# A change to a kernel

A Trainium2 kernel in raw Bass. Each change is traced through the code before it is run; then its result is given, and at the end why.

## The inputs

From the reference program:

~~~python
D_MODEL = 1024
BATCH = 1
SEQ = 512
DEPTH = 2
N_MIXERS = 2
N_NSA_LAYERS = (DEPTH + 1) // 2
N_RG_LAYERS = DEPTH // 2
EPS = 1e-6
NSA_HEADS = 16
NSA_GROUPS = 4
NSA_HPG = NSA_HEADS // NSA_GROUPS
HEAD_DIM = 64
CMP_STRIDE = 16
CMP_BLOCK = 2 * CMP_STRIDE
CMP_HIDDEN = 256
SEL_BLOCK = 64
SEL_TOP_N = 8
WINDOW = 512
Q_BLOCK = 128
N_BRANCH = 3
Q_DIM = NSA_HEADS * HEAD_DIM
KV_DIM = NSA_GROUPS * HEAD_DIM
NSA_IN = Q_DIM + 6 * KV_DIM + N_BRANCH * NSA_HEADS
RNN_WIDTH = 1408
RNN_BLOCKS = 16
RNN_BLOCK_W = RNN_WIDTH // RNN_BLOCKS
CONV_WIDTH = 4
RG_C = 8.0
FFN_HIDDEN = ((8 * D_MODEL // 3 + 255) // 256) * 256
N_ATTN_LAYERS = (DEPTH + 1) // 2
N_RWKV_LAYERS = DEPTH // 2
DA_HEADS = 8
DA_HEAD_DIM = D_MODEL // (2 * DA_HEADS)
DA_QBLOCK = 128
RMS_EPS = 1e-5
RW_HEAD = 64
RW_HEADS = D_MODEL // RW_HEAD
RW_DECAY_LORA = max(32, int(round(1.8 * D_MODEL ** 0.5 / 32)) * 32)
RW_AAA_LORA = max(32, int(round(1.8 * D_MODEL ** 0.5 / 32)) * 32)
RW_GN_EPS = 64e-5
def setup_inputs(seed=0):
    out = dict(first_inputs(seed))
    for name, value in second_inputs(seed + 1).items():
        if name != "x":
            out[name + "_2"] = value
    return out
def setup_inputs(seed=0):
    import zlib
    import numpy as np
    out = dict(_drawn_inputs(seed))
    spreads = {}
    factors = {'nsa_cmp_pos': 3.14,
     'nsa_q_gain': 5.862,
     'nsa_k_gain': 5.378,
     'rg_b_a': 8.0,
     'rg_b_x': 8.0,
     'attn_subln_g_2': 6.655,
     'rw_w1_2': 8.0,
     'rw_w2_2': 8.0,
     'rw_a0_2': 5.053,
     'rw_k_k_2': 7.627,
     'rw_k_a_2': 5.778,
     'rw_lnx_g_2': 21.73,
     'rw_lnx_b_2': 25.229,
     'moe_rg_b_2': 4.776,
     'moe_re_b_2': 6.945}
    for name, (base, spread) in spreads.items():
        noise = np.random.default_rng([zlib.crc32(name.encode()), seed]).standard_normal(out[name].shape)
        drawn = base * np.exp(spread * noise) if base else spread * noise
        out[name] = __import__('jax').numpy.asarray(drawn.astype(out[name].dtype))
    for name, factor in factors.items():
        out[name] = (out[name] * factor).astype(out[name].dtype)
    return out
~~~

## The kernel

This version passes the check below. Parts that the changes do not touch are left out, as marked.

~~~python
import math
from contextlib import ExitStack
import concourse.bass as bass
from concourse import mybir
F32 = mybir.dt.float32
F32R = mybir.dt.float32r
BF16 = mybir.dt.bfloat16
I32 = mybir.dt.int32
U32 = mybir.dt.uint32
P = 128
SEQ = 512
D = 1024
KD = D // P
# ... lines 14 to 16 left out
RNN = 1408
RB = 16
RW = RNN // RB
KR = RNN // P
# ... lines 21 to 28 left out
        self.eng, self.sem, self.n, self.base = eng, sem, 0, None
    def link(self, ins):
        self.n += 1
        ins.then_inc(self.sem, 1)
        self.eng.wait_ge(self.sem, self.n if self.base is None else self.base + self.n)
        return ins
# ... lines 35 to 62 left out
class EarlyWeights:
    def __init__(self, B, name, st, kt, cols, loads, tile=None, head=0, second=False, side="left"):
        self.B, self.head = B, head
# ... lines 66 to 73 left out
        if head:
            self.hi = st.enter_context(B.nc.sbuf_tensor(name + "_h0", [P, head, cols], F32R, side=side))
            self.lo = st.enter_context(B.nc.sbuf_tensor(name + "_l0", [P, head, cols], F32R, side=side))
# ... lines 77 to 83 left out
    def load(self, sp):
        for dst, src in self.loads:
            sp.dma_start(dst, src).then_inc(self.loaded, 16)
        if self.second is not None:
            for dst, src in self.second_loads:
                sp.dma_start(dst, src).then_inc(self.second_loaded, 16)
def dense(B, name, n, tiles, kt, kp, width, loads, x, act_body=None, dve_body=None, unrolled=False, xhi=None, xlo=None, is_split=False, pool_body=None, dve_head=None, norm=None, early=None, sp_tail=None, slots=None, coming=None):
    nc, ACT, ALU = B.nc, B.ACT, B.ALU
    with ExitStack() as st:
# ... lines 93 to 95 left out
        whi = st.enter_context(nc.sbuf_tensor(name + "_whi", [kp, 2, kt, tiles * width], F32R))
        wlo = st.enter_context(nc.sbuf_tensor(name + "_wlo", [kp, 2, kt, tiles * width], F32R))
# ... lines 98 to 101 left out
        ps = st.enter_context(nc.psum_tensor(name + "_ps", [P, 2 * tiles, SEQ], F32))
# ... lines 103 to 117 left out
        def _(sp):
            def load(i, slot, r):
                if early and is_first(i) or ahead and is_second(i):
                    return
                if not first(i):
                    sp.wait_ge(lo_done, i - 1)
                for dst, src in loads(slots[slot], i):
                    sp.dma_start(dst, src).then_inc(w_loaded[slot], 16)
# ... lines 126 to 135 left out
        def _(pe):
            def products(i, slot, r):
# ... lines 138 to 147 left out
                for o, k in order:
# ... lines 149 to 153 left out
                    high, low = whi[:, slot, k, cols], wlo[:, slot, k, cols]
                    if is_first(i) and k < head:
                        high, low = early.hi[:, k, cols], early.lo[:, k, cols]
# ... lines 157 to 210 left out
        def _(dve):
# ... lines 212 to 246 left out
            def split():
                if norm:
                    norm.ready_to_scale(dve)
                    for k in range(kt + 1):
                        if k < kt:
                            norm.scale(dve, k)
                        if k:
                            dve.wait_ge(x_hi_done, k)
                            norm.remainder(k - 1, xlo[:, k - 1], xhi[:, k - 1]).then_inc(x_split, 1)
# ... lines 256 to 262 left out
        last = B.nc.tensor.matmul(out[c * 32:(c + 1) * 32, 0:P], B.ones_d[:, 0:32], src[:, c * P:(c + 1) * P], start=(k == 0), stop=(k == KD - 1))
# ... lines 264 to 266 left out
        last = B.nc.tensor.matmul(out[:, c * P:(c + 1) * P], B.ident[:, 32 * c:32 * c + 1].broadcast_to([P, P]), rows, start=True, stop=True)
    return last
class RmsModulate:
    def __init__(self, B, name, st, gain, layer, part, scaled, rstd, summed_early=False):
        nc = B.nc
        self.summed_early = summed_early
        self.B, self.gain, self.layer, self.part, self.t, self.rstd = B, gain, layer, part, scaled, rstd
        self.coef = st.enter_context(nc.sbuf_tensor(name + "_coef", [P, KD], F32))
        self.ps = st.enter_context(nc.psum_tensor(name + "_ps", [P, SEQ], F32))
# ... lines 276 to 280 left out
    def square(self, act):
        B = self.B
        for k in self.on_act:
            B.nc.scalar.activation(self.t[:, k], B.xT[:, k], B.ACT.Square).then_inc(self.act_squared, 1)
    def square_rest(self, dve):
        B = self.B
# ... lines 287 to 289 left out
        B = self.B
# ... lines 291 to 301 left out
        B = self.B
# ... lines 303 to 305 left out
        B = self.B
# ... lines 307 to 309 left out
        B, ALU = self.B, self.B.ALU
        B.nc.vector.scalar_tensor_tensor(out=self.coef[:], in0=B.modT[:, self.layer, self.part + 1], scalar=1.0,
                                         in1=B.cols(self.gain, self.layer * KD, KD), op0=ALU.add, op1=ALU.mult).then_inc(self.coef_ready, 1)
# ... lines 313 to 319 left out
        B, ALU = self.B, self.B.ALU
        B.nc.vector.scalar_tensor_tensor(out=self.t[:, k], in0=B.xT[:, k], scalar=self.coef[:, k:k + 1], in1=self.ps[:],
                                         op0=ALU.mult, op1=ALU.mult).then_inc(self.scaled, 1)
    def remainder(self, k, xlo, xhi):
        B, ALU = self.B, self.B.ALU
        return B.nc.vector.scalar_tensor_tensor(out=xlo, in0=self.t[:, k], scalar=B.modT[:, self.layer, self.part, k:k + 1],
                                                in1=xhi.bitcast(F32), op0=ALU.add, op1=ALU.subtract)
def constants(B, norm, early):
    nc, A = B.nc, B.A
    ACT, ALU = B.ACT, B.ALU
    with ExitStack() as st:
        ps = st.enter_context(nc.psum_tensor("c_ps", [P, 7, 512], F32))
# ... lines 332 to 340 left out
        B.cmp_mask = st.enter_context(nc.sbuf_tensor("c_cmp_mask", [P, TC, 32], F32))
        B.router_loaded = nc.alloc_semaphore("router_loaded")
        B.ahead_loaded = [nc.alloc_semaphore(f"ahead_loaded{u}") for u in range(AHEAD)]
        B.y_dram = nc.dram_tensor("expert_rows", (ROOM * BLK, D), F32, kind="Internal").ap()
        pool_chain, turned, taken, masks_zero = B.sem("c_pool_chain"), B.sem("c_turned"), B.sem("c_taken"), B.sem("c_masks_zero")
        block = st.enter_context(nc.Block())
        B.vec = {}
# ... lines 348 to 368 left out
        def _(dve):
# ... lines 370 to 378 left out
            for u in range(4):
                dve.wait_ge(turned, u + 1)
                for q in range(2):
                    nc.vector.tensor_copy(B.xT[:, 2 * u + q], ps[:, (2 * u + q) % 4]).then_inc(taken, 1)
# ... lines 383 to 394 left out
        def _(act):
# ... lines 396 to 401 left out
            act.wait_ge(taken, KD)
# ... lines 403 to 434 left out
        def _(pe):
            pe.wait_ge(x_loaded, 16)
            pe.wait_ge(pool_chain, 2)
            for u in range(4):
                if u >= 2:
                    pe.wait_ge(taken, 2 * (u - 1))
# ... lines 441 to 464 left out
            pe.wait_ge(taken, KD)
# ... lines 466 to 469 left out
def add_mixed(B, layer, part, tiles=2):
# ... lines 471 to 477 left out
def ffn(B, layer, next_weights=None):
# ... lines 479 to 482 left out
    with ExitStack() as st:
# ... lines 484 to 492 left out
        early = EarlyWeights(B, f"ffn{layer}_out", st, KF, P, out_loads, out_first, head=KD)
        with ExitStack() as s2:
# ... lines 495 to 497 left out
            gated = s2.enter_context(nc.sbuf_tensor(f"ffn{layer}_silu", [P, 2, SEQ], F32))
# ... lines 499 to 503 left out
            def product(dve, i, slot, ps):
                nc.vector.tensor_tensor(h[:, slot], gated[:, slot], ps[:, 1], ALU.mult).then_inc(h_chain, 1)
                dve.wait_ge(h_chain, i * 2 + 1)
                row = lambda T: T[:, bass.ds(i, 1)].rearrange("p o t -> p (o t)")
                nc.vector.tensor_copy(row(hhi), h[:, slot]).then_inc(h_chain, 1)
# ... lines 509 to 518 left out
def nsa(B):
# ... lines 520 to 531 left out
    with ExitStack() as st:
# ... lines 533 to 540 left out
        early = EarlyWeights(B, "nsa_in", x_scope, KD, 2 * P, loads, head=7)
# ... lines 542 to 561 left out
        with ExitStack() as s2:
            whi_g = s2.enter_context(nc.sbuf_tensor("cp_whi_g", [P, KD, 48], F32R))
            wlo_g = s2.enter_context(nc.sbuf_tensor("cp_wlo_g", [P, KD, 48], F32R))
            gT = s2.enter_context(nc.sbuf_tensor("cp_gT", [48, SEQ], F32))
# ... lines 566 to 568 left out
            w1 = s2.enter_context(nc.sbuf_tensor("cp_w1", [P, 2, 16, 256], F32))
# ... lines 570 to 584 left out
            psH = s2.enter_context(nc.psum_tensor("cp_psH", [P, 2, 2, P], F32))
# ... lines 586 to 594 left out
            turned, v_taken, squared, summed, rooted, root_inverted, q_scaled, inverted = (B.sem("cp_" + s) for s in (
# ... lines 596 to 606 left out
            def _(pe):
# ... lines 608 to 642 left out
                for u in range(12):
                    pe.wait_ge(squared, u + 1)
# ... lines 645 to 683 left out
            def _(act):
                def square(u):
                    nc.scalar.activation(sq[:, u % 4], projT[:, HEADED[u]], ACT.Square).then_inc(squared, 1)
# ... lines 687 to 700 left out
                nc.scalar.activation(gT[:], psT[0:48], ACT.Sigmoid).then_inc(gate_done, 1)
# ... lines 702 to 710 left out
                nc.scalar.activation(ksq[:], psO[:, 0:4 * NC], ACT.Square).then_inc(keys_squared, 1)
# ... lines 712 to 719 left out
            def _(dve):
# ... lines 721 to 764 left out
                for h in range(2):
                    half = slice(h * HD, (h + 1) * HD)
# ... lines 767 to 780 left out
        early = EarlyWeights(B, "nsa_out", st, KD, 256, out_loads, head=KD // 2, second=True)
        nsa_attention(B, projT, kz, kcz, vnat, vcz, gates, ohi, olo, early)
        dense(B, "nsa_out", 4, 2, KD, P, P, out_loads, None, dve_body=add_mixed(B, 0, 2), xhi=ohi, xlo=olo, is_split=True, early=early, slots=(out_first[:], early.second[:]))
def nsa_attention(B, projT, kz, kcz, vnat, vcz, gates, ohi, olo, early):
# ... lines 785 to 792 left out
    with ExitStack() as st:
# ... lines 794 to 797 left out
        sums = sb("sums", [P, KEEP, 2])
# ... lines 799 to 809 left out
        taken = [B.sem(f"na_taken{h}") for h in range(2)]
        valued, hi_taken, out_taken = (B.sem("na_" + s) for s in ("valued", "hi_taken", "out_taken"))
        c_scored, c_shifted, c_exped, c_weighed, c_normed, c_turned, c_taken, c_valued, chain_sem = (
            B.sem("na_c_" + s) for s in ("scored", "shifted", "exped", "weighed", "normed", "turned", "taken", "valued", "chain"))
# ... lines 814 to 818 left out
        def _(sp):
            early.load(sp)
            for r, (layer, part) in enumerate(PARTS):
# ... lines 822 to 825 left out
        def _(pe):
            def scores(v):
# ... lines 828 to 831 left out
                for h in range(2):
                    half = slice(h * HD, (h + 1) * HD)
# ... lines 834 to 847 left out
            def turn(u):
                it, i, b = UNITS[u]
                pe.wait_ge(normed, u + 1)
                for h in range(2):
                    if u:
                        pe.wait_ge(taken[h], u)
# ... lines 854 to 856 left out
            def value(u):
                it, i, b = UNITS[u]
                for h in range(2):
                    pe.wait_ge(taken[h], u + 1)
# ... lines 861 to 877 left out
            def modulation_rows(r):
                pe.wait_ge(m_loaded, 16 * (r + 1))
                if r:
                    pe.wait_ge(m_added, r)
                for k in range(KD):
                    for t in range(4):
                        last = nc.tensor.matmul(psC[t * 32:(t + 1) * 32, 0:256], B.cond[:, k:k + 1].broadcast_to([P, 32]), modw[:, k, t * 256:(t + 1) * 256],
                                                start=(k == 0), stop=(k == KD - 1))
                last.then_inc(m_summed, 1)
# ... lines 887 to 894 left out
            for u in range(U):
# ... lines 896 to 906 left out
                if l == 3:
                    value_blocks(it)
                    if rounds_of[it] > 0:
                        modulation_rows(first_round[it])
# ... lines 911 to 916 left out
        def _(dve):
# ... lines 918 to 941 left out
            def take_turned(u):
# ... lines 943 to 946 left out
                V.tensor_copy(probT[:, u % 2, 1, 0:(i + 1) * P], psT[:, 1, 0:(i + 1) * P]).then_inc(taken[1], 1)
# ... lines 948 to 982 left out
        def _(act):
# ... lines 984 to 1000 left out
            def take_turned(u):
# ... lines 1002 to 1005 left out
                nc.scalar.activation(probT[:, u % 2, 0, 0:(i + 1) * P], psT[:, 0, 0:(i + 1) * P], ACT.Copy).then_inc(taken[0], 1)
# ... lines 1007 to 1036 left out
def rg_lru(B):
# ... lines 1038 to 1040 left out
    PAD = 3
    GROUP = 3
    with ExitStack() as st:
        yhi = st.enter_context(nc.sbuf_tensor("rg_yhi", [P, KR, SEQ], F32R))
        ylo = st.enter_context(nc.sbuf_tensor("rg_ylo", [P, KR, SEQ], F32R))
        came = st.enter_context(nc.sbuf_tensor("rg_came", [P, KD * 2 * P], F32))
        out_loads = lambda w, i: [(w[:, :, :], w_out[:, :, bass.ds(i * P, P)])]
        early = EarlyWeights(B, "rg_out", st, KR, P, out_loads, came[:, 0:KR * P].rearrange("p (k n) -> p k n", k=KR))
        scope = ExitStack()
        gT = scope.enter_context(nc.sbuf_tensor("rg_gT", [P, KR, SEQ], F32))
        conv = scope.enter_context(nc.sbuf_tensor("rg_conv", [P, KR, SEQ], F32))
        inner = scope.enter_context(nc.sbuf_tensor("rg_inner", [P, 2, SEQ], F32))
        decay = scope.enter_context(nc.sbuf_tensor("rg_decay", [P, 2, KR], F32))
        xhi = yhi[:, 0:KD]
        xlo = ylo[:, 0:KD]
        band = scope.enter_context(nc.sbuf_tensor("rg_band", [P, 2, (3 * KR - 2) * P], F32))
        x_scope = ExitStack()
        in_second = x_scope.enter_context(nc.sbuf_tensor("rg_in_w1", [P, KD, 2 * P], F32))
        raw = x_scope.enter_context(nc.sbuf_tensor("rg_raw", [P, 2, PAD + SEQ], F32))
        band_at = lambda t, j: (3 * t - 1 + (j - t + 1)) * P
        pieces = []
        for n in range(RB):
            at = n * RW
            while at < (n + 1) * RW:
                t = at // P
                end = min((t + 1) * P, (n + 1) * RW)
                pieces.append((n, t, at, end))
                at = end
        tanhed, gelued, convolved, conv_chain, cubed, band_zeroed, band_loaded = (
            B.sem("rg_" + s) for s in ("tanhed", "gelued", "convolved", "conv_chain", "cubed", "band_zeroed", "band_loaded"))
        def gelu_tanh(act, i):
            act.wait_ge(cubed, i + 1)
            nc.scalar.activation(inner[:, i % 2], inner[:, i % 2], ACT.Tanh, scale=math.sqrt(2.0 / math.pi)).then_inc(tanhed, 1)
        def gelu_product(dve, i):
            dve.wait_ge(tanhed, i + 1)
# ... lines 1076 to 1081 stand in the diff
            if i >= 2:
                act.wait_ge(gelued, i - 1)
            nc.scalar.activation(inner[:, slot], ps[:, 0], ACT.Square)
            if i >= 2:
                act.wait_ge(convolved, i - 1)
            else:
                act.wait_ge(conv_chain, 1)
            return nc.scalar.activation(raw[:, slot, PAD:], ps[:, 1], ACT.Copy)
        def convolve(dve, i, slot, ps):
# ... lines 1091 to 1104 stand in the diff
            pool.wait_ge(band_zeroed, 1)
            for g, name in enumerate(("rg_w_a", "rg_w_x")):
                for n, t, at, end in pieces:
                    c = band_at(t, t) + n * RW - t * P
                    pool.dma_start(band[at - t * P:end - t * P, g, c:c + RW], A[name][0, n, at - n * RW:end - n * RW, :]).then_inc(band_loaded, 16)
            pool.wait_ge(band_loaded, 16 * 2 * len(pieces))
        def pad(dve):
            nc.vector.memset(raw[:, :, 0:PAD], 0.0).then_inc(conv_chain, 1)
        dense(B, "rg_in", KR, 2, KD, P, P,
              lambda w, i: [(w[:, :, 0:P], w_in[:, :, i * P:(i + 1) * P]),
                            (w[:, :, P:2 * P], w_in[:, :, i * P + RNN:(i + 1) * P + RNN])],
              None, act_body=take, dve_body=convolve, xhi=xhi, xlo=xlo, unrolled=True, norm=RmsModulate(B, "n1_1", x_scope, "norm1_g", 1, 0, gT[:, 0:KD], conv[:, KR - 1]), pool_body=load_band, dve_head=pad, slots=(came[:].rearrange("p (k n) -> p k n", k=KD), in_second[:]))
        x_scope.close()
        with ExitStack() as s2:
            sb = lambda name, shape: s2.enter_context(nc.sbuf_tensor("rga_" + name, shape, F32))
            a = sb("a", [P, 2 * GROUP, SEQ])
            th = sb("th", [P, 2 * GROUP, SEQ])
            ig = sb("ig", [P, GROUP, SEQ])
            q = sb("q", [P, 2, SEQ])
            t = sb("t", [P, 6, KR])
            modw = sb("modw", [P, 2, 2 * D])
            ps = s2.enter_context(nc.psum_tensor("rga_ps", [P, 6, SEQ], F32))
# ... lines 1127 to 1129 left out
            modrow = inner
            ada_w = A["ada_w"][1].rearrange("(k p) n -> p k n", p=P)
            chain_sem, multiplied, gated, tanhed_a, lam_ready, lam_exp, decay_ready = (
                B.sem("rga_" + s) for s in ("chain", "multiplied", "gated", "tanhed", "lam_ready", "lam_exp", "decay_ready"))
            products, decayed, squared, widened, rooted, scanned, y_ready, y_split = (B.sem("rga_" + s) for s in (
                "products", "decayed", "squared", "widened", "rooted", "scanned", "y_ready", "y_split"))
# ... lines 1136 to 1147 stand in the diff
                def modulation_rows(m):
                    k, h = m // 2, m % 2
                    pe.wait_ge(m_loaded[h], 16 * (k + 1))
                    for t in range(4):
                        last = nc.tensor.matmul(ps_m[t * 32:(t + 1) * 32, h], B.cond[:, k:k + 1].broadcast_to([P, 32]), modw[:, h, t * 512:(t + 1) * 512],
                                                start=(k == 0), stop=(k == KD - 1))
                    last.then_inc(m_summed, 1)
                def turn_modulation():
                    pe.wait_ge(m_rowed, 1)
                    pe.wait_ge(gated, 2 * KR)
                    for h in range(2):
                        for j in range(4):
                            last = nc.tensor.transpose(ps[:, h, j * P:(j + 1) * P], modrow[:, h, j * P:(j + 1) * P], B.ident[:])
                    last.then_inc(m_turned, 1)
# ... lines 1162 to 1178 stand in the diff
                gelu_tanh(act, KR - 1)
# ... lines 1180 to 1188 stand in the diff
                def split(group):
                    for j in group:
                        act.wait_ge(y_ready, j + 1)
                        nc.scalar.activation(yhi[:, j], conv[:, j], ACT.Copy).then_inc(y_split, 1)
                for m, group in enumerate(groups):
# ... lines 1194 to 1223 stand in the diff
                            pool.wait_ge(widened, j - 1)
                        nc.gpsimd.tensor_tensor(q[:, j % 2], a[:, j % SL], a[:, j % SL], ALU.mult).then_inc(squared, 1)
            @block.vector
            def _(dve):
                chain = Chain(dve, chain_sem)
# ... lines 1229 to 1234 stand in the diff
                chain.link(nc.vector.reciprocal(t[:, 3], t[:, 3]))
                chain.link(nc.vector.tensor_tensor(t[:, 3], t[:, 3], t[:, 2], ALU.mult))
                chain.link(nc.vector.tensor_tensor(t[:, 4], t[:, 3], t[:, 3], ALU.mult))
                chain.link(nc.vector.tensor_scalar(t[:, 5], t[:, 4], 1.0 / 19.0, None, ALU.mult))
# ... lines 1239 to 1241 left out
                chain.link(nc.vector.tensor_scalar(t[:, 0], t[:, 0], 0.0, 8.0, ALU.max, ALU.mult))
                chain.link(nc.vector.scalar_tensor_tensor(out=decay[:, 0], in0=t[:, 5], scalar=16.0, in1=t[:, 0], op0=ALU.mult, op1=ALU.add))
                nc.vector.tensor_scalar(decay[:, 1], decay[:, 0], -1.0, None, ALU.mult).then_inc(decay_ready, 1)
                def split(group):
# ... lines 1246 to 1257 stand in the diff
                        chain.link(nc.vector.tensor_tensor(conv[:, j], conv[:, j], th[:, j % SL], ALU.mult))
# ... lines 1259 to 1265 stand in the diff
                    nc.vector.tensor_tensor(B.modT[:, 1, 2 + 2 * h:4 + 2 * h].rearrange("p a (h j) -> p (a h) j", j=4),
                                            ps[:, h].rearrange("p (j t x) -> p t j x", t=4, x=32)[:, :, :, 0],
                                            B.cols("ada_b", (8 + 2 * h) * KD, 2 * KD).rearrange("p (t j) -> p t j", j=4), ALU.add)
        scope.close()
        dense(B, "rg_out", KD, 1, KR, P, P,
              out_loads, None, dve_body=add_mixed(B, 1, 2, tiles=1), xhi=yhi, xlo=ylo, is_split=True, early=early)
ALPHA = (2 * 2) ** 0.25
def add_deepnorm(B):
    nc, ALU = B.nc, B.ALU
    def body(dve, i, slot, ps):
# ... lines 1276 to 1302 left out
def diff_attention(B, early_in, right):
# ... lines 1304 to 1307 left out
    N = KD * TC
    LAST = TC - 1
    with ExitStack() as st:
# ... lines 1311 to 1313 left out
        early = EarlyWeights(B, "da_out", st, KD, 256, out_loads, head=KD // 2)
        with ExitStack() as s2:
# ... lines 1316 to 1318 left out
            dense(B, "da_in", 12, 2, KD, P, P, qkv_loads(B), B.xT, early=early_in, slots=(early_in.w[:], odd[:]),
                  act_body=lambda i, slot, ps: nc.scalar.activation(projT[:, bass.ds(i * 2, 2)], ps, ACT.Copy, scale=SC if i < 4 else 1.0),
# ... lines 1321 to 1330 left out
            scored, maxed, exped, combined, turned, taken, valued, o_taken, squared, v_turned, v_taken = (B.sem("da_" + x) for x in (
                "scored", "maxed", "exped", "combined", "turned", "taken", "valued", "o_taken", "squared", "v_turned", "v_taken"))
# ... lines 1333 to 1342 left out
            def _(sp):
                early.load(sp)
# ... lines 1345 to 1349 left out
            def _(pe):
                def scores(v):
# ... lines 1352 to 1354 left out
                    for c in range(2):
                        h = slice(c * HD, (c + 1) * HD)
# ... lines 1357 to 1370 left out
                def turn(u):
                    pe.wait_ge(combined, u + 1)
                    if u >= 2:
                        pe.wait_ge(taken, u - 1)
# ... lines 1375 to 1377 left out
                def value(u):
                    n, i = u // TC, u % TC
                    pe.wait_ge(taken, u + 1)
# ... lines 1381 to 1415 left out
            def _(act):
# ... lines 1417 to 1428 left out
                def square(n):
# ... lines 1430 to 1432 left out
                    nc.scalar.activation(sq[:], onat[:, n], ACT.Square).then_inc(squared, 1)
                def root(half):
                    act.wait_ge(varied, half + 1)
                    part = slice(16 * half, 16 * half + 16)
# ... lines 1437 to 1444 left out
                for u in range(N):
# ... lines 1446 to 1451 left out
                    nc.scalar.activation(diffT[:, u % 2, 0:keys(u)], psT[:, u % 2, 0:keys(u)], ACT.Copy).then_inc(taken, 1)
# ... lines 1453 to 1466 left out
            def _(dve):
# ... lines 1468 to 1483 left out
                def sum_squares(n):
                    dve.wait_ge(squared, n + 1)
                    nc.vector.tensor_reduce(ssq[:, TC * n:TC * (n + 1)], sq[:], mybir.AxisListType.X, ALU.add).then_inc(summed, 1)
                def variances(half):
                    part = slice(16 * half, 16 * half + 16)
# ... lines 1489 to 1492 left out
                def factors(half):
                    part = slice(16 * half, 16 * half + 16)
# ... lines 1495 to 1540 left out
        B.ahead = [units[:, u] for u in range(AHEAD)]
        dense(B, "da_out", KD // 2, 2, KD, P, P,
              out_loads, None, dve_body=add_deepnorm(B), xhi=ohi, xlo=olo, is_split=True, early=early, sp_tail=lambda sp: ask_gate_and_up(B, sp, 0, B.ahead))
def norm_moe(B, layer, gain, bias, mixer=None):
    nc, A, ACT, ALU = B.nc, B.A, B.ACT, B.ALU
    N = f"moe{layer}_"
# ... lines 1547 to 1549 left out
    with ExitStack() as st:
# ... lines 1551 to 1555 left out
        with ExitStack() as s2:
# ... lines 1557 to 1564 left out
            before = sb(s2, "before", [P, P])
# ... lines 1566 to 1586 left out
            ps = s2.enter_context(nc.psum_tensor(N + "ps", [P, 8, 512], F32))
# ... lines 1588 to 1592 left out
            summed, mean_taken, averaged, centred, squared, varied, rooted, inverted, spreaded = (B.sem(N + s) for s in (
# ... lines 1594 to 1628 left out
            def _(sp):
                w_gu, w_down = A["moe_w_gu_2"], A["moe_w_down_2"]
                def load(u, e):
                    part = u % PARTS
                    if part == 2:
                        place = unit(u).rearrange("p (a m) n -> p a (m n)", a=2)
                        rows = w_down[layer][bass.ds(e, 1)].rearrange("o (a p m) n -> p (o a) (m n)", a=2, p=P)
                    else:
                        place = unit(u).rearrange("p k n -> p (k n)")
                        rows = w_gu[layer][bass.ds(e, 1), part * HID:(part + 1) * HID].rearrange("o (p k) n -> p (o k n)", p=P)
                    sp.dma_start(place, rows).then_inc(loaded[u % UNITS], 16)
# ... lines 1640 to 1661 left out
            def _(pe):
# ... lines 1663 to 1667 left out
                for k in range(KD):
                    pe.wait_ge(squared, k + 1)
# ... lines 1670 to 1700 left out
                nc.tensor.matmul(psR, before[:], both, start=True, stop=True).then_inc(ranked, 1)
# ... lines 1702 to 1752 left out
            def _(act):
                act.wait_ge(summed, 1)
                nc.scalar.activation(mean, psM[:, 0:P], ACT.Copy).then_inc(mean_taken, 1)
                for k in range(KD):
# ... lines 1757 to 1759 left out
                    nc.scalar.activation(sq[k % 2], B.xT[:, k], ACT.Square).then_inc(squared, 1)
# ... lines 1761 to 1917 left out
def combine_and_store(B, N, y_dram, dest, gate):
    nc, ACT, ALU = B.nc, B.ACT, B.ALU
    with ExitStack() as st:
# ... lines 1921 to 1925 left out
        ps = st.enter_context(nc.psum_tensor(N + "e_ps", [P, TC, D], F32))
        got = [[B.sem(f"{N}e_got{k}{c}") for c in range(TC)] for k in range(2)]
        rows_loaded, ident_ready, diag_ready, weighed, summed, centre_ready, squared, rooted, inverted, gained, scaled, biased, x_ordered, finished, stored = (
            B.sem(N + "e_" + x) for x in ("rows_loaded", "ident_ready", "diag_ready", "weighed", "summed", "centre_ready", "squared", "rooted", "inverted", "gained", "scaled", "biased", "x_ordered", "finished", "stored"))
        block = st.enter_context(nc.Block())
        one = lambda T, c: T[:, c:c + 1]
# ... lines 1932 to 1972 left out
        def _(act):
# ... lines 1974 to 1976 left out
            for c in range(TC):
                act.wait_ge(centre_ready, c + 1)
                if c:
                    act.wait_ge(squared, c)
                nc.scalar.activation(sq[:], yg[:, 1, c], ACT.Square, bias=one(less, c), accum_out=one(spare, c)).then_inc(squared, 1)
                act.wait_ge(squared, c + 1)
# ... lines 1983 to 1988 left out
        def _(dve):
# ... lines 1990 to 2002 left out
            def finish(c, parts):
                dve.wait_ge(rooted, c + 1)
                nc.vector.reciprocal(one(rstd, c), one(root, c)).then_inc(inverted, 1)
                if c < TC - 1:
                    return
                dve.wait_ge(inverted, c + 1)
                dve.wait_ge(gained, c + 1)
                n = D // parts
                for h in range(parts):
                    cols = slice(h * n, (h + 1) * n)
                    nc.vector.scalar_tensor_tensor(out=done[:, c, cols], in0=done[:, c, cols], scalar=one(rstd, c), in1=bias[:, cols], op0=ALU.mult, op1=ALU.add).then_inc(finished, 1)
# ... lines 2014 to 2023 left out
def rwkv_operands(B, dest, gate, AR, K, Bt, Vn, bonus, scale, l_dram, xt_dram, x_dram):
# ... lines 2025 to 2032 left out
    with ExitStack() as st:
# ... lines 2034 to 2055 left out
        ps = st.enter_context(nc.psum_tensor("ro_ps", [P, 8, SEQ], F32))
# ... lines 2057 to 2065 left out
        keyed, k_taken, squared, summed, rooted, inverted, spread = (B.sem("ro_" + x) for x in (
            "keyed", "k_taken", "squared", "summed", "rooted", "inverted", "spread"))
        differed, exped, bonused, bonus_summed, bonus_ready, r_taken, b_decayed, finished, decayed = (B.sem("ro_" + x) for x in (
# ... lines 2069 to 2082 left out
        x_taken, weighed, joined, centre_ready, row_squared, row_rooted, row_inverted, shift_ready, scaled, scaled_rest, turned, normed = (
            B.sem("ro_ln_" + x) for x in ("x_taken", "weighed", "joined", "centre_ready", "squared", "rooted", "inverted",
                                          "shift_ready", "scaled", "scaled_rest", "turned", "normed"))
        one = lambda T, c: T[:, c:c + 1]
        at = lambda c: slice(c * P, (c + 1) * P)
# ... lines 2088 to 2126 left out
        def _(pe):
            def inner(q):
                psH, weights = ((psHa, a1), (psHw, w1))[q]
# ... lines 2130 to 2362 left out
        def _(dve):
# ... lines 2364 to 2429 left out
            def finish(u):
                dve.wait_ge(spread, u + 1)
                link(nc.vector.tensor_tensor(At[:, u], At[:, u], psB[:, u % 2], ALU.mult))
                dve.wait_ge(b_decayed, u + 1)
                nc.vector.tensor_tensor(Bt[:, u], Bt[:, u], At[:, u], ALU.mult)
                nc.vector.scalar_tensor_tensor(out=At[:, u], in0=At[:, u], scalar=-1.0, in1=e2[:, u % 2], op0=ALU.mult, op1=ALU.mult).then_inc(finished, 1)
# ... lines 2436 to 2510 left out
        Bt = sb(st, "B", [P, KD, SEQ])
# ... lines 2512 to 2530 left out
        early = EarlyWeights(B, "rw_out", st, KD, 256, out_loads, tile=quarters(Bt)[:, 0], head=KD // 2)
        B.ahead = [AR[:, u].rearrange("p (k a) n -> p k (a n)", a=2) for u in range(AHEAD)]
# ... lines 2533 to 2535 left out
def rwkv_result(B, AR, K, Vn, bonus, mixed_g, g_w1, ohi, olo, early):
# ... lines 2537 to 2541 left out
    with ExitStack() as st:
        sb = lambda name, shape: st.enter_context(nc.sbuf_tensor("rwy_" + name, shape, F32))
        sums, rstd, gain = sb("sums", [P, 2, KD, NCH]), sb("rstd", [P, KD, NCH]), sb("gain", [P, KD, HD])
        sq = sb("sq", [P, 2, NCH, HD])
        w2, hid = sb("w2", [RP, 2, D]), sb("hid", [RP, 2, SEQ])
        ps = st.enter_context(nc.psum_tensor("rwy_ps", [P, 4, SEQ], F32))
        psO = st.enter_context(nc.psum_tensor("rwy_psO", [P, 2, SEQ], F32))
        psH = st.enter_context(nc.psum_tensor("rwy_psH", [RP, 2, SEQ], F32))
        sem = lambda name: B.sem("rwy_" + name)
        w2_loaded, gain_loaded, hidden, activated, produced, gate_taken = sem("w2_loaded"), sem("gain_loaded"), sem("hidden"), sem("activated"), sem("produced"), sem("gate_taken")
        summed, centred, squared, varied, rooted, chain_sem = sem("summed"), sem("centred"), sem("squared"), sem("varied"), sem("rooted"), sem("chain")
# ... lines 2553 to 2740 left out
def wkv(B, AR, K, Bt, Vn, scale, l_dram, xt_dram, x_dram, bonus, mixed_g, tmp, g_w1):
    nc, ACT, ALU = B.nc, B.ACT, B.ALU
    A, R = 0, 1
    PQ, N = 4, 2 * NCH
# ... lines 2745 to 2761 left out
        ps = st.enter_context(nc.psum_tensor("wkv_ps", [P, 8, SEQ], F32))
        sem = lambda name: B.sem("wkv_" + name)
# ... lines 2764 to 2989 left out
    B = Build()
    B.nc, B.A, B.out = nc, A, out
    B.ACT, B.ALU = mybir.ActivationFunctionType, mybir.AluOpType
    held = []
    def sem(name):
        held.append(nc.alloc_semaphore(name))
        return held[-1]
    B.sem = sem
# ... lines 2998 to 3001 left out
    B.recycle = recycle
# ... lines 3003 to 3017 left out
    B.upper_copies = ("nsa_q_gain", "nsa_k_gain")
    B.vector_rows = [t0, t1, t2, t3, [flat("ada_b")]]
    def cols(name, start=0, n=None):
        name = {"q_gain": "nsa_q_gain", "k_gain": "nsa_k_gain"}.get(name, name)
        tile, at, count = B.vec[name]
        n = count if n is None else n
        return B.vecT[:, tile * P + at + start:tile * P + at + start + n]
    B.cols = cols
    B.gate_col = lambda layer, part, k: B.modT[:, layer, part, bass.ds(k, 1)]
# ... lines 3027 to 3029 left out
        B.xT = sb("xT", [P, KD, SEQ])
        B.ident = sb("ident", [P, P])
        B.ones_d = sb("ones_d", [P, P])
        B.ones_p = sb("ones_p", [P, P])
        B.ones = sb("ones", [P, P])
        B.head_mean = sb("head_mean", [P, P])
        B.causal = sb("causal", [P, P])
        B.ident_b = sb("ident_b", [P, P], BF16)
        B.causal_b = sb("causal_b", [P, P], BF16)
        B.cmp_mask_b = sb("cmp_mask_b", [P, TC, 32], BF16)
        B.half_in = sb("half_in", [P, 12, 24])
        B.half_out = B.ident[0:24, 0:24].rearrange("r (u h) -> r u h", h=2).unsqueeze(3).broadcast_to([24, 12, 2, HD])
        B.vecT = sb("vecT", [P, NV * P])
        B.cond = sb("cond", [P, KD])
        B.modT = sb("modT", [P, 2, 6, KD])
        B.wr = sb("wr", [P, 2, KD, GROUPS + EXPERTS])
        B.br = sb("br", [1, 2, GROUPS + EXPERTS])
        B.eps_rms = sb("eps_rms", [P, 1])
        B.eps_ln = sb("eps_ln", [P, 1])
        B.eps_gn = sb("eps_gn", [P, 1])
# ... lines 3050 to 3080 left out
~~~

## The check

Each version is built for the chip and then run in the instruction-level simulator with its race detector on. The run must end, and the outputs must be finite and agree with the reference within bounds. A version can fail by a data race, a semaphore race, a deadlock, NaN or inf, wrong values, a read of memory that it has not written, or a refusal by the build. The simulator fills memory that was never written with NaN and refuses most reads of bytes that still belong to an earlier tile. The race detector takes semaphore waits and drains, with what follows from them, as order. Queue order serves between TensorE's matmuls and transposes, except in the row-tile case below; on another engine it does not order a compute instruction's write after an earlier compute instruction's read, whatever the distance. It also counts as data races, when nothing orders them, two engines on one PSUM bank and 32-partition quadrant, reads included; two matmuls from different row tiles of one tiling mode into one bank and quadrant; and two Pool instructions in which different Q7 cores both read or both write the same 16 partitions, the cores being counted from each operand's start partition. A wait on an engine's compute instruction covers its earlier compute instructions. Most reads of SBUF or PSUM bytes last written under another tensor's name are refused, padding included.

## Change 1, to the kernel above

~~~diff
--- before.py
+++ after.py
@@ -1076,6 +1076,14 @@
             nc.vector.scalar_tensor_tensor(out=gT[:, i], in0=inner[:, i % 2], scalar=1.0, in1=gT[:, i], op0=ALU.add, op1=ALU.mult).then_inc(gelued, 1)
         def take(i, slot, ps):
             act = nc.scalar
+            if i == KR - 1:
+                act.wait_ge(convolved, i - 1)
+                taken = nc.scalar.activation(raw[:, slot, PAD:], ps[:, 1], ACT.Copy)
+                gelu_tanh(act, i - 1)
+                nc.scalar.activation(gT[:, i], ps[:, 0], ACT.Copy)
+                act.wait_ge(gelued, i - 1)
+                nc.scalar.activation(inner[:, slot], ps[:, 0], ACT.Square)
+                return taken
             if i >= 1:
                 gelu_tanh(act, i - 1)
             nc.scalar.activation(gT[:, i], ps[:, 0], ACT.Copy)
@@ -1091,14 +1099,18 @@
             def link(k, ins):
                 ins.then_inc(conv_chain, 1)
                 dve.wait_ge(conv_chain, i * 4 + (k + 2))
-            if i >= 1:
+            if 1 <= i < KR - 1:
                 gelu_product(dve, i - 1)
             tap = lambda s: raw[:, slot, s:s + SEQ]
             link(0, nc.vector.tensor_scalar(conv[:, i], tap(0), B.cols("rg_conv_w", i, 1), B.cols("rg_conv_b", i, 1), ALU.mult, ALU.add))
             for s in (1, 2):
                 link(s, nc.vector.scalar_tensor_tensor(out=conv[:, i], in0=tap(s), scalar=B.cols("rg_conv_w", i + s * KR, 1), in1=conv[:, i], op0=ALU.mult, op1=ALU.add))
             nc.vector.scalar_tensor_tensor(out=conv[:, i], in0=tap(3), scalar=B.cols("rg_conv_w", i + 3 * KR, 1), in1=conv[:, i], op0=ALU.mult, op1=ALU.add).then_inc(convolved, 1)
-            link(3, nc.vector.tensor_scalar(inner[:, slot], inner[:, slot], 0.044715, 1.0, ALU.mult, ALU.add))
+            if i < KR - 1:
+                gelu_cube(dve, i, slot)
+        def gelu_cube(dve, i, slot):
+            nc.vector.tensor_scalar(inner[:, slot], inner[:, slot], 0.044715, 1.0, ALU.mult, ALU.add).then_inc(conv_chain, 1)
+            dve.wait_ge(conv_chain, i * 4 + 5)
             nc.vector.tensor_tensor(inner[:, slot], inner[:, slot], gT[:, i], ALU.mult).then_inc(cubed, 1)
         def load_band(pool):
             nc.gpsimd.memset(band[:], 0.0).then_inc(band_zeroed, 1)
@@ -1136,12 +1148,20 @@
             groups = [range(0, 3), range(3, 6), range(6, 9), range(9, KR)]
             block = s2.enter_context(nc.Block())
             SL = 2 * GROUP
+            TOP, BOTTOM = slice(0, P // 2), slice(P // 2, P)
+            rows_asked = lambda j: 2 * KD if j == KR - 1 else j + (j + 1) // 2
+            def rows_meet(j):
+                before, behind = j * P % RW, RW - (j + 1) * P % RW
+                meet = before <= P // 2 and behind <= P // 2
+                assert meet or (RW - before <= 32 and RW - behind <= 32)
+                return meet
             @block.sync
             def _(sp):
-                early.load(sp)
                 for m in range(2 * KD):
                     if m >= 2:
                         sp.wait_ge(m_summed, m - 1)
+                    if m == 2:
+                        early.load(sp)
                     sp.dma_start(modw[:, m % 2], ada_w[:, m // 2, (1 + m % 2) * 2 * D:(2 + m % 2) * 2 * D]).then_inc(m_loaded[m % 2], 16)
             @block.tensor
             def _(pe):
@@ -1162,17 +1182,30 @@
                 for j in range(KR):
                     if j >= 3:
                         pe.wait_ge(gated, 2 * (j - 2))
-                    near = [u for u in (j - 1, j, j + 1) if 0 <= u < KR]
-                    for g in range(2):
-                        for u in near:
-                            at = band_at(u, j)
-                            last = nc.tensor.matmul(ps[:, 2 * (j % 3) + g], band[:, g, at:at + P], conv[:, u], start=(u == near[0]), stop=(u == near[-1]))
-                        last.then_inc(multiplied, 1)
-                    if 3 <= j < KR - 1:
-                        modulation_rows(2 * (j - 3))
-                        modulation_rows(2 * (j - 3) + 1)
-                for m in range(2 * (KR - 4), 2 * KD):
-                    modulation_rows(m)
+                    into = lambda g: ps[:, 2 * (j % 3) + g]
+                    weights = lambda g, u: band[:, g, band_at(u, j):band_at(u, j) + P]
+                    own = lambda g, start: nc.tensor.matmul(into(g), weights(g, j), conv[:, j], start=start, stop=False)
+                    own(0, True)
+                    if j in (0, KR - 1):
+                        own(1, True)
+                        u = 1 if j == 0 else j - 1
+                        for g in range(2):
+                            last = nc.tensor.matmul(into(g), weights(g, u), conv[:, u], start=False, stop=True)
+                    elif rows_meet(j):
+                        for g in range(2):
+                            if g:
+                                own(1, False)
+                            nc.tensor.matmul(into(g), weights(g, j - 1)[BOTTOM], conv[BOTTOM, j - 1], start=False, stop=(g == 1))
+                            last = nc.tensor.matmul(into(1 - g), weights(1 - g, j + 1)[TOP], conv[TOP, j + 1], start=(g == 0), stop=(g == 1))
+                    else:
+                        own(1, True)
+                        for g in range(2):
+                            nc.tensor.matmul(into(g)[0:32], weights(g, j - 1)[:, 0:32], conv[:, j - 1], start=False, stop=True)
+                            last = nc.tensor.matmul(into(g)[P - 32:P], weights(g, j + 1)[:, P - 32:P], conv[:, j + 1], start=False, stop=True)
+                    last.then_inc(multiplied, 1)
+                    if j:
+                        for m in range(rows_asked(j - 1), rows_asked(j)):
+                            modulation_rows(m)
                 turn_modulation()
             @block.scalar
             def _(act):
@@ -1180,9 +1213,11 @@
                 act.wait_ge(lam_ready, 1)
                 nc.scalar.activation(t[:, 2], t[:, 1], ACT.Exp, scale=-1.0).then_inc(lam_exp, 1)
                 act.wait_ge(decay_ready, 1)
-                def finish(group):
+                def decays(group):
+                    act.wait_ge(tanhed_a, group[-1] + 1)
                     for j in group:
                         nc.scalar.activation(a[:, j % SL], a[:, j % SL], ACT.Exp, scale=decay[:, 1, j:j + 1]).then_inc(decayed, 1)
+                def roots(group):
                     for j in group:
                         act.wait_ge(widened, j + 1)
                         nc.scalar.activation(th[:, j % SL], th[:, j % SL], ACT.Sqrt).then_inc(rooted, 1)
@@ -1194,30 +1229,34 @@
                     for j in group:
                         if j >= SL:
                             act.wait_ge(scanned, j - SL + 1)
-                        act.wait_ge(multiplied, 2 * j + 1)
+                        act.wait_ge(multiplied, j + 1)
                         nc.scalar.activation(a[:, j % SL], ps[:, 2 * (j % 3)], ACT.Sigmoid, bias=B.cols("rg_b_a", j, 1)).then_inc(gated, 1)
-                        act.wait_ge(multiplied, 2 * j + 2)
                         if j >= GROUP:
                             act.wait_ge(products, j - GROUP + 1)
                         nc.scalar.activation(ig[:, j % GROUP], ps[:, 2 * (j % 3) + 1], ACT.Sigmoid, bias=B.cols("rg_b_x", j, 1)).then_inc(gated, 1)
                         act.wait_ge(gated, 2 * j + 1)
                         nc.scalar.activation(th[:, j % SL], a[:, j % SL], ACT.Tanh, scale=decay[:, 0, j:j + 1]).then_inc(tanhed_a, 1)
-                    act.wait_ge(tanhed_a, group[-1] + 1)
+                    if m >= 2:
+                        split(groups[m - 2])
                     if m:
-                        split(groups[m - 1])
-                    finish(group)
+                        roots(groups[m - 1])
+                    decays(group)
                 act.wait_ge(m_summed, 2 * KD)
                 act.wait_ge(tanhed, KR)
                 act.wait_ge(gelued, KR)
                 nc.scalar.activation(modrow[:], ps_m[:], ACT.Copy).then_inc(m_rowed, 1)
+                roots(groups[-1])
+                split(groups[-2])
                 split(groups[-1])
             @block.gpsimd
             def _(pool):
                 for group in groups:
                     for j in group:
                         pool.wait_ge(gated, 2 * j + 2)
-                        pool.wait_ge(multiplied, min(2 * (j + 2), 2 * KR))
+                        pool.wait_ge(multiplied, min(j + 2, KR))
                         nc.gpsimd.tensor_tensor(conv[:, j], ig[:, j % GROUP], conv[:, j], ALU.mult).then_inc(products, 1)
+                    if group is groups[-1]:
+                        break
                     for j in group:
                         pool.wait_ge(decayed, j + 1)
                         if j >= 2:
@@ -1229,6 +1268,8 @@
                 lam = B.cols("rg_lam")
                 chain.link(nc.vector.tensor_scalar(t[:, 0], lam, -1.0, None, ALU.mult))
                 nc.vector.tensor_tensor(t[:, 1], t[:, 0], lam, ALU.max).then_inc(lam_ready, 1)
+                gelu_product(dve, KR - 2)
+                gelu_cube(dve, KR - 1, (KR - 1) % 2)
                 gelu_product(dve, KR - 1)
                 dve.wait_ge(lam_exp, 1)
                 chain.link(nc.vector.tensor_scalar(t[:, 3], t[:, 2], 2.0, None, ALU.add))
@@ -1246,12 +1287,7 @@
                     for j in group:
                         dve.wait_ge(y_split, j + 1)
                         nc.vector.tensor_tensor(ylo[:, j], conv[:, j], yhi[:, j].bitcast(F32), ALU.subtract)
-                for m, group in enumerate(groups):
-                    if m:
-                        split(groups[m - 1])
-                    for j in group:
-                        dve.wait_ge(squared, j + 1)
-                        nc.vector.scalar_tensor_tensor(out=th[:, j % SL], in0=q[:, j % 2], scalar=1.0, in1=th[:, j % SL], op0=ALU.add, op1=ALU.mult).then_inc(widened, 1)
+                def scans(group):
                     for j in group:
                         dve.wait_ge(rooted, j + 1)
                         dve.wait_ge(products, j + 1)
@@ -1259,7 +1295,22 @@
                         nc.vector.tensor_tensor_scan(conv[:, j], a[:, j % SL], conv[:, j], 0.0, ALU.mult, ALU.add).then_inc(scanned, 1)
                         dve.wait_ge(scanned, j + 1)
                         nc.vector.scalar_tensor_tensor(out=conv[:, j], in0=conv[:, j], scalar=0.5, in1=gT[:, j], op0=ALU.mult, op1=ALU.mult).then_inc(y_ready, 1)
+                for m, group in enumerate(groups):
+                    if m:
+                        scans(groups[m - 1])
+                    if m >= 2:
+                        split(groups[m - 2])
+                    if group is groups[-1]:
+                        for j in group:
+                            dve.wait_ge(decayed, j + 1)
+                            dve.wait_ge(widened, j - 1)
+                            nc.vector.tensor_tensor(q[:, j % 2], a[:, j % SL], a[:, j % SL], ALU.mult).then_inc(squared, 1)
+                    for j in group:
+                        dve.wait_ge(squared, j + 1)
+                        nc.vector.scalar_tensor_tensor(out=th[:, j % SL], in0=q[:, j % 2], scalar=1.0, in1=th[:, j % SL], op0=ALU.add, op1=ALU.mult).then_inc(widened, 1)
+                scans(groups[-1])
                 dve.wait_ge(y_ready, KR)
+                split(groups[-2])
                 split(groups[-1])
                 dve.wait_ge(m_turned, 1)
                 for h in range(2):
~~~

### Trace

1. Hunks in order.
 - `take`: for i = 10 the raw copy comes first and is returned; tanh(9), the gT copy and the Square follow.
 - `convolve`/`gelu_cube`: tile 10's cube and `gelu_product(9)` leave the first block. Touches conv_chain, cubed, inner, gT.
 - SP: `early.load` moves to m == 2.
 - PE: the three-tile band product becomes own + half-row or 32-column pieces. `multiplied` now counts once per j, and `rows_asked` places the modulation rows.
 - ACT: `finish` is split into `decays` and `roots`, roots one group late and splits two groups late.
 - Pool: new `multiplied` thresholds; the last group's squares are dropped.
 - DVE: gelu for tiles 9 and 10, `scans` one group late, last squares on DVE, splits later.

2. take(10), slot 0. `act.wait_ge(convolved, i - 1)` is 9, so convolve(8), last reader of raw slot 0, is done. tanh(9) waits cubed 10 from convolve(9), which needs nothing of take(10). The Square into inner[0] waits gelued 9, given by `gelu_product(8)` inside convolve(9). No cycle.

3. Does returning `taken` signal too early? Later ACT instructions still read ps[:, 0] and write gT[10] and inner[0]. Tile 10 is the last, so no tile of this loop reuses the PSUM, and convolve(10) now reads only raw. The cube runs in the next block. PE there reads `band`, whose loads only Pool waited for in the first block, with no wait printed before its loop, in the passing version too, so that version needs the block boundary to complete the engines' work. The same boundary covers ACT's late writes.

4. conv_chain: pad gives 1, each i gives 3 links plus 1 cube. i = 0: links wait 2, 3, 4 and the cube waits 5. i = 10: links wait 42, 43, 44; the cube in block two brings 45 and waits `i * 4 + 5` = 45. It agrees.

5. Block two start. DVE: lam_ready, product(9) with tanhed 10 already reached, cube(10) giving cubed 11, product(10) waiting tanhed 11. ACT: `gelu_tanh(act, KR - 1)` waits cubed 11, then lam_ready. No mutual wait. inner is reused as modrow only after `act.wait_ge(gelued, KR)`.

6. Is the band arithmetic right? before/behind for j = 1..9: 40/8, 80/56, 32/16, 72/64, 24/24, 64/72, 16/32, 56/80, 8/40. Odd j meet, even j do not. For even j, 88−before and 88−behind are 8/32, 16/24, 24/16, 32/8, all ≤ 32, so the assert holds. When meeting, the nonzero rows are the last `before` rows of tile j−1 (in BOTTOM) and the first `behind` of tile j+1 (in TOP). Otherwise the nonzero output channels lie in 0:32 and 96:128, with all 128 input rows kept. Values are unchanged apart from summation order.

7. Accumulation flags. Meeting j: bank 0 has own start, BOTTOM, TOP; bank 1 has TOP start, own without start, BOTTOM. Each start covers all 128 outputs and 512 columns. Not meeting: own starts both banks, then quadrants 0 and 3 add. Quadrants 1 and 2 never see stop=True; the Trainium skill's PSUM page says `last_mm` has no observable effect and allows a synchronised read of a partial sum.

8. Do row tiles collide in a bank? Order: own(0), BOTTOM→bank 0, TOP→bank 1, own(1), BOTTOM→bank 1, TOP→bank 0. Adjacent half-row matmuls go to different banks. Each pair sharing a bank, BOTTOM/TOP on 0 and TOP/BOTTOM on 1, has the full-height own(1) between. It belongs to another tiling mode, so queue order serves on both its sides. The 32-column pieces share full row height. Operands start at partition 64 or 0 on both sides, which are legal positions.

9. PSUM reuse and conv overwriting. ACT waits multiplied j+1, after the last matmul of both banks; the matmul page says MATMULs complete in program order. PE tile j waits gated 2(j−2), covering tile j−3's two reads. Pool overwrites conv[j] after min(j+2, 11), so tile j+1's reads are done.

10. Modulation: rows_asked is 0, 2, 3, 5, 6, 8, 9, 11, 12, 14, 16, each m from 0 to 15 once in order. SP's m = 2 waits m_summed 1, from row 0 at j = 1. `early.load` writes came, whose rg_in use ended a block earlier.

11. Pipeline waits. ACT m=0: gates 0–2, decays. DVE m=0 widens 0–2. ACT m=1: gates 3–5, roots(g0) on widened 3, decays. DVE m=1: scans(g0), widens 3–5; Pool's square 5 needs widened 4, which of the scans needs scans(g0) only. ACT m=2: j = 6..8 wait scanned 1..3, available; split(g0) waits y_ready 3; roots(g1). DVE m=2: scans(g1), split(g0). ACT m=3: j = 9, 10 wait scanned 4, 5 and products 7, 8; roots(g2) waits widened 9. Pool product 8 needs multiplied 10; PE tile 9 needs gated 14, already past. No circle.

12. Last group. `squared` gets 1–9 from Pool and 10, 11 from DVE. DVE passed `squared` 9 in widening 8 before adding its own, so the increments are ordered. q[1] for j = 9 waits widened 8, and q[0] for j = 10 waits widened 9, so earlier readers are done. `decayed` 10 and 11 order a and th. roots(g3) follows the modrow copy, whose m_summed 16 needs PE and SP and, through gated 16, ACT's gates up to tile 7, which come earlier on ACT; DVE's scans(g3) then run.

13. Slot reuse: a and th slot j%6 wait scanned j−5, and the scan follows the th product through `chain.link`. Pool's read of a precedes scanned through squared, widened, rooted. ACT's in-place Exp waits tanhed_a. Splits cover g0 to g3 once on each engine.

14. No fault was found. The riskiest access is TOP into bank 0 after BOTTOM into it, closed by `own(1, False)` between them. A residue of doubt remains over that ordering and the never-stopped quadrants. A pass is forecast.

Verdict before the run: it passes the check (chance of passing: 80 in 100).

### Result

The version failed with a data race.

~~~text
PsumBankConflict: PSUM bank conflict (core 0): PE WRITE(rga_ps) and the earlier PE WRITE(rga_ps) both use PSUM bank 3, partitions 0-31, and nothing orders them: the earlier instruction is PE instruction #4469 and engine PE is only synchronized with PE instructions through #4462. PSUM collision: two Tensor Engine matmuls from different row tiles (stationary operands at SBUF partitions 0 and 64, tiling mode 64x128) write the same PSUM bank quadrant (partitions 0-127 and 0-127) without ordering. The PE array runs different row tiles of one tiling mode concurrently; on trn2 this is NRT error 1004 (PSUM_COLLISION) at 4 or more fp32 columns per matmul and silently wrong sums at 1-2 columns.
Prior Instruction I-6825 :  PE Matmult out=[dt.float32@rga_ps_set+1536:[[3072, 128], [1, 512]]] in=[dt.float32@rg_conv_set+1024:[[5632, 64], [1, 512]], dt.float32@rg_band_set+4608:[[7936, 64], [1, 128]]] start_tensor_calc=True stop_tensor_calc=False tile_size=(64, 128) tile_position=(0, 0) 
Current Instruction I-6827 :  PE Matmult out=[dt.float32@rga_ps_set+1536:[[3072, 128], [1, 512]]] in=[dt.float32@rg_conv_set+360448:[[5632, 64], [1, 512]], dt.float32@rg_band_set+512000:[[7936, 64], [1, 128]]] start_tensor_calc=False stop_tensor_calc=True tile_size=(64, 128) tile_position=(64, 0) 
~~~

## Trying a fix

The message names two matmuls into `rga_ps` bank 3, which is `2 * (j % 3) + 1` for j = 1. I-6825 is TOP: rows 0-63 of conv tile 2 (offset 1024). I-6827 is BOTTOM: rows from partition 64 of conv tile 0. Only `own(1, False)` stands between them, and PE is synchronized only through #4462, before #4469. Step 8 took the full-height matmul as order, but it supplies no wait between the row tiles. The changed `rows_meet` branch brought this in. Bank 2 has the same slip: BOTTOM at g = 0, TOP at g = 1. A repair can use a completion wait. One after `own(1, False)`, on the first TOP, covers both banks, since that wait also covers the earlier BOTTOM; all five meeting tiles share these lines.

~~~diff
--- before.py
+++ after.py
@@ -1144,6 +1144,6 @@
             chain_sem, multiplied, gated, tanhed_a, lam_ready, lam_exp, decay_ready = (
                 B.sem("rga_" + s) for s in ("chain", "multiplied", "gated", "tanhed", "lam_ready", "lam_exp", "decay_ready"))
-            products, decayed, squared, widened, rooted, scanned, y_ready, y_split = (B.sem("rga_" + s) for s in (
-                "products", "decayed", "squared", "widened", "rooted", "scanned", "y_ready", "y_split"))
+            products, decayed, squared, widened, rooted, scanned, y_ready, y_split, halved = (B.sem("rga_" + s) for s in (
+                "products", "decayed", "squared", "widened", "rooted", "scanned", "y_ready", "y_split", "halved"))
             groups = [range(0, 3), range(3, 6), range(6, 9), range(9, KR)]
             block = s2.enter_context(nc.Block())
@@ -1196,6 +1196,9 @@
                             if g:
                                 own(1, False)
+                                pe.wait_ge(halved, (j + 1) // 2)
                             nc.tensor.matmul(into(g), weights(g, j - 1)[BOTTOM], conv[BOTTOM, j - 1], start=False, stop=(g == 1))
                             last = nc.tensor.matmul(into(1 - g), weights(1 - g, j + 1)[TOP], conv[TOP, j + 1], start=(g == 0), stop=(g == 1))
+                            if g == 0:
+                                last.then_inc(halved, 1)
                     else:
                         own(1, True)
~~~

Meeting tiles are j = 1, 3, 5, 7, 9, so `halved` reaches 1 to 5 and `(j + 1) // 2` asks for exactly those. The first TOP is issued before the wait and depends on nothing later, so no deadlock arises. Both second half-row matmuls then follow completed ones. `multiplied` still counts once per j. The risks are one more semaphore in a budget that is partly unprinted, and a later fault that the early stop hid. Chance of passing: 85 in 100.

The patched version stopped with an error in the simulator.

~~~text
RuntimeError: Attempt to read from psum tensor rga_ps but that data is in the middle of an accumulation group. 
~~~

### A second try, on top of the first

The bank conflict no longer stops the run; an accumulation fault that it hid now shows. The message names `rga_ps` but no bank. At the even tiles j = 2 to 8, `own(1, True)` follows `own(0, True)`, and both open a group over 128 partitions with `stop=False`. The two pieces stop only partitions 0-31 and 96-127. ACT then reads all 128 through Sigmoid, with 32-95 still open. Step 7 weighed this against the chip's flags alone. Tile 0, tile 10 and the meeting tiles all end full-width with a stop. A repair can use a closing matmul over every partition: the j + 1 product gets all columns, the j - 1 piece stays narrow and unstopped. Stopping `own` would make the pieces add after a stop, which nothing printed shows to be accepted.

~~~diff
--- before.py
+++ after.py
@@ -1204,6 +1204,6 @@
                         own(1, True)
                         for g in range(2):
-                            nc.tensor.matmul(into(g)[0:32], weights(g, j - 1)[:, 0:32], conv[:, j - 1], start=False, stop=True)
-                            last = nc.tensor.matmul(into(g)[P - 32:P], weights(g, j + 1)[:, P - 32:P], conv[:, j + 1], start=False, stop=True)
+                            nc.tensor.matmul(into(g)[0:32], weights(g, j - 1)[:, 0:32], conv[:, j - 1], start=False, stop=False)
+                            last = nc.tensor.matmul(into(g), weights(g, j + 1), conv[:, j + 1], start=False, stop=True)
                     last.then_inc(multiplied, 1)
                     if j:
~~~

Each bank of an even tile now opens and closes over all 128 partitions, with the narrow piece inside the group. The added columns of the j + 1 weights are zeros from the band memset, so they add nothing, as in the passing version. Counts, semaphores and waits stay as they were. What remains is a fault later in the block, in the delayed scans or splits, that both early stops hid. Chance of passing: 86 in 100.

The patched version passed the check.

The run confirms both repairs together, though not on a chip: the first clears the bank conflict, and the second closes the open groups. The `halved` wait cures the row-tile fault for banks 0 and 1 of each pair. The full-width j + 1 product closes the quadrants that the check refused to have read, and gives up that product's 32-column form at j = 2, 4, 6 and 8. That second repair serves only the check: the flag changes nothing on the chip, and the added columns add zeros. The delayed scans and splits needed no mending. No further place needs mending.

## Why change 1 failed

The deciding rule for the first fault comes from the check's text: queue order does not serve between matmuls from different row tiles of one tiling mode into one PSUM bank and quadrant, and the intervening full-height matmul did not count as order. Before the change every band product took all 128 input rows, so there were no row tiles to order.

The Trainium skill's PSUM page makes concurrent row tiles in one bank real harm (error 1004 or wrong sums). Whether a full-height matmul between them keeps them apart on a chip is not shown by these runs, so harm here is unclear.

The second fault has its own rule, shown by the second run: as its message puts it, the simulator refuses a read of PSUM that is still in the middle of an accumulation group, so here each partition of a group that is read needs the group closed there first by a matmul with `stop=True`. Before the change the last product of each bank covered all 128 partitions with `stop=(u == near[-1])`. On the chip the flag has no observable effect, as step 7 recalled, so this is a fault for the check and not a shown harm to the values.

The trace in hindsight. Step 8 went wrong. It listed the exact pair, "TOP/BOTTOM on 1", then closed it with "It belongs to another tiling mode, so queue order serves on both its sides." It assumed that two queue-ordered neighbours make the outer two matmuls ordered, without testing that against the check's wording, which excepts the row-tile case from queue order.

The printed code showed no semaphore wait between `weights(1 - g, j + 1)[TOP]` at g = 0 and `weights(g, j - 1)[BOTTOM]` at g = 1; `last.then_inc(multiplied, 1)` comes only after both. Step 9's cited fact that matmuls complete in program order does not override the row-tile exception.

Step 7 saw that quadrants 1 and 2 never get `stop=True` and set it aside by what the chip does. The check is run in a simulator, which keeps its own account of open groups; the original loop, which stopped all 128 partitions, never put that to the test.

Step 14 repeated the error of step 8 in calling the access "closed by `own(1, False)`". It named both doubts, that ordering and the never-stopped quadrants, and forecast a pass all the same. Both were faults, and the first hid the second.

To carry over. When a change makes matmuls from different row tiles of one tiling mode write one PSUM bank and quadrant, look for a semaphore wait or a drain that orders each such pair, directly or through what follows from it; a full-height matmul queued between them does not count as order for this checker. When it narrows the outputs, check also that the stopping matmuls cover every partition of the group that is read, even where the chip ignores the flag.
